# A change to a kernel

A Trainium2 kernel in Tile for eight cores. Each change is traced through the code before it is run; then its result is given, and at the end why.

## The inputs

From the reference program:

~~~python
D_MODEL = 1024
BATCH = 1
SEQ = 2048
DEPTH = 1
CHUNK = 64
Q_BLOCK = 128
N_MIXERS = 3
D_FF = 4 * D_MODEL
EPS = 1e-6
A_HEADS = 8
A_HEAD_DIM = D_MODEL // (2 * A_HEADS)
A_V_DIM = 2 * A_HEAD_DIM
POOL_WINDOWS = (2, 4, 8, 16)
POOL_GROUP = D_MODEL // len(POOL_WINDOWS)
C_HEADS = 8
C_HEAD_DIM = D_MODEL // C_HEADS
C_KV_HEADS = 2
IDX_HEADS = 8
IDX_DIM = 64
TOPK_MAX = 256
C_SPLIT_SIZES = (C_HEADS * C_HEAD_DIM, C_KV_HEADS * C_HEAD_DIM, C_KV_HEADS * C_HEAD_DIM,
                 IDX_HEADS * IDX_DIM, IDX_DIM, IDX_HEADS)
C_IN = sum(C_SPLIT_SIZES)
kernel_name = "hybrid_diffattn_pool_dsa_trunk"
_drawn_inputs = setup_float32
def setup_float32(seed: int = 0) -> dict:
    key = jax.random.key(0)
    ks = jax.random.split(key, 24)
    f32 = jnp.float32
    nA, nB, nC = _n_layers_of(0), _n_layers_of(1), _n_layers_of(2)
    def w(k, shape, fan_in, gain=1.0):
        return jax.random.normal(k, shape, f32) * (gain * fan_in ** -0.5)
    def g(k, shape):
        return 1.0 + 0.02 * jax.random.normal(k, shape, f32)
    def lam(k, shape):
        return 0.1 * jax.random.normal(k, shape, f32)
    return {
        "x": jax.random.normal(ks[0], (BATCH, SEQ, D_MODEL), f32),
        "norm1_g": g(ks[1], (DEPTH, D_MODEL)),
        "norm2_g": g(ks[2], (DEPTH, D_MODEL)),
        "a_w_in": w(ks[3], (nA, D_MODEL, 3 * D_MODEL), D_MODEL),
        "a_q_norm_g": g(ks[4], (nA, A_HEAD_DIM)),
        "a_k_norm_g": g(ks[5], (nA, A_HEAD_DIM)),
        "a_lambda_q1": lam(ks[6], (nA, A_HEAD_DIM)),
        "a_lambda_k1": lam(ks[7], (nA, A_HEAD_DIM)),
        "a_lambda_q2": lam(ks[8], (nA, A_HEAD_DIM)),
        "a_lambda_k2": lam(ks[9], (nA, A_HEAD_DIM)),
        "a_subln_g": g(ks[10], (nA, A_V_DIM)),
        "a_w_out": w(ks[11], (nA, A_HEADS * A_V_DIM, D_MODEL), A_HEADS * A_V_DIM, 0.5),
        "b_w_group": w(ks[12], (nB, len(POOL_WINDOWS), POOL_GROUP, POOL_GROUP), POOL_GROUP),
        "b_scale": g(ks[13], (nB, D_MODEL)),
        "c_w_in": w(ks[14], (nC, D_MODEL, C_IN), D_MODEL),
        "c_q_norm_g": g(ks[15], (nC, C_HEAD_DIM)),
        "c_k_norm_g": g(ks[16], (nC, C_HEAD_DIM)),
        "c_w_out": w(ks[17], (nC, C_HEADS * C_HEAD_DIM, D_MODEL), C_HEADS * C_HEAD_DIM, 0.5),
        "mlp_w1": w(ks[18], (DEPTH, D_MODEL, D_FF), D_MODEL),
        "mlp_w2": w(ks[19], (DEPTH, D_FF, D_MODEL), D_FF, 0.5),
    }
def setup_float32(seed=0):
    import zlib
    import numpy as np
    out = dict(_drawn_inputs(seed))
    spreads = {}
    factors = {'norm1_g': 3.651,
     'norm2_g': 4.854,
     'a_q_norm_g': 7.743,
     'a_k_norm_g': 6.673,
     'a_lambda_q1': 5.427,
     'a_lambda_k2': 8.0,
     'a_subln_g': 6.43}
    for name, (base, spread) in spreads.items():
        noise = np.random.default_rng([zlib.crc32(name.encode()), seed]).standard_normal(out[name].shape)
        drawn = base * np.exp(spread * noise) if base else spread * noise
        out[name] = __import__('jax').numpy.asarray(drawn.astype(out[name].dtype))
    for name, factor in factors.items():
        out[name] = (out[name] * factor).astype(out[name].dtype)
    return out
def setup_inputs():
    return {k: jnp.asarray(v).astype(jnp.bfloat16) for k, v in setup_float32(0).items()}
~~~

## The kernel

This version passes the check below.

~~~python
from contextlib import ExitStack
import concourse.bass as bass
import concourse.tile as tile
from concourse import mybir
from concourse.kernels.custom_comms.mesh import (
    tile_mesh_allgather_device,
    tile_mesh_alltoall_device,
)
from concourse.masks import make_identity
F32 = mybir.dt.float32
BF = mybir.dt.bfloat16
FH = mybir.dt.float16
AF = mybir.ActivationFunctionType
OP = mybir.AluOpType
AX = mybir.AxisListType
GROUPS = [list(range(8))]
EPS = 1e-6
NEG = -1.0e30
BOUND = 32.0
BOUND_BITS = 0x42000000
PBUFS = 16
def input_shard_spec():
    return {}
def slow_attention(nc, sp, psS, psA, psT, qkv, ident, gqk, gsub, epsc, cvec, slow):
    qT = sp.tile([128, 2048], FH, name="qT_s")
    kT = sp.tile([128, 2048], FH, name="kT_s")
    v = sp.tile([128, 16, 128], BF, name="v_s")
    maskL = sp.tile([128, 128], BF, name="maskL")
    maskR = sp.tile([128, 128], BF, name="maskR")
    nc.vector.memset(maskL[:], 0.0)
    nc.vector.memset(maskR[:], 0.0)
    for r in (0, 64):
        nc.vector.memset(maskL[r : r + 1, 0:64], 1.0)
        nc.vector.memset(maskR[r : r + 1, 64:128], NEG)
    for c in range(4):
        qkv(c, sp, psA, psT, qT, kT, v, gqk)
    for i in range(16):
        W = (i + 1) * 128
        nch = (W + 511) // 512
        S = [sp.tile([128, 2048], F32, name="S", bufs=2) for m in range(2)]
        cm = sp.tile([128, 2, 4], F32, name="cm")
        for c in range(nch):
            w = min(512, W - c * 512)
            last = c == nch - 1
            ps = psS.tile([128, 2, 512], F32, name="s")
            for m in range(2):
                r = slice(m * 64, m * 64 + 64)
                nc.tensor.matmul(
                    ps[:, m, 0:w], lhsT=qT[r, i * 128 : (i + 1) * 128], rhs=kT[r, c * 512 : c * 512 + w],
                    start=True, stop=True, skip_group_check=True,
                )
            if last:
                for m in range(2):
                    r = slice(m * 64, m * 64 + 64)
                    nc.tensor.matmul(
                        ps[:, m, w - 128 : w], lhsT=maskL[r, :], rhs=maskR[r, :], start=False, stop=True,
                        skip_group_check=True,
                    )
            for m in range(2):
                nc.vector.tensor_scalar(
                    out=S[m][:, c * 512 : c * 512 + w], in0=ps[:, m, 0:w], scalar1=1.0, scalar2=-3.0e38,
                    op0=OP.mult, op1=OP.max, accum_out=cm[:, m, c : c + 1],
                )
        nm = sp.tile([128, 2], F32, name="nm")
        nc.vector.tensor_reduce(out=nm[:], in_=cm[:, :, 0:nch], op=OP.max, axis=AX.X, negate=True)
        P = [sp.tile([128, 2048], BF, name="P_s", bufs=2) for m in range(2)]
        l = sp.tile([128, 2], F32, name="l")
        for m in range(2):
            nc.scalar.activation(
                out=P[m][:, 0:W], in_=S[m][:, 0:W], func=AF.Exp, bias=nm[:, m : m + 1], scale=1.0,
                accum_out=l[:, m : m + 1],
            )
        rr = sp.tile([128, 2], F32, name="rr")
        nc.vector.reciprocal(out=rr[:], in_=l[:])
        nc.vector.tensor_tensor(out=rr[:], in0=rr[:], in1=cvec[:], op=OP.mult)
        dg = sp.tile([128, 2, 128], BF, name="dg")
        for m in range(2):
            nc.vector.tensor_scalar(
                out=dg[:, m, :], in0=ident[:], scalar1=rr[:, m : m + 1], scalar2=None, op0=OP.mult
            )
        po = psA.tile([128, 512], F32, name="acc")
        for c in range(nch):
            nk = min(4, i + 1 - c * 4)
            pt = psT.tile([128, 4, 128], F32, name="pt")
            for j in range(nk):
                for m in range(2):
                    nc.tensor.matmul(
                        pt[:, j, :], lhsT=P[m][:, (c * 4 + j) * 128 : (c * 4 + j + 1) * 128], rhs=dg[:, m, :],
                        start=m == 0, stop=m == 1,
                    )
            pd = sp.tile([128, 4, 128], BF, name="pd")
            nc.scalar.copy(out=pd[:, 0:nk, :], in_=pt[:, 0:nk, :])
            for j in range(nk):
                nc.tensor.matmul(
                    po[:, 0:128], lhsT=pd[:, j, :], rhs=v[:, c * 4 + j, :],
                    start=c == 0 and j == 0, stop=c * 4 + j == i,
                )
        junk = sp.tile([128, 128], BF, name="junk")
        os_ = sp.tile([128, 4], F32, name="os")
        nc.scalar.activation(out=junk[:], in_=po[:, 0:128], func=AF.Square, accum_out=os_[:, 0:1])
        nc.scalar.activation(out=os_[:, 1:2], in_=os_[:, 0:1], func=AF.Ln, scale=1.0 / 128, bias=epsc[:])
        nc.scalar.activation(out=os_[:, 2:3], in_=os_[:, 1:2], func=AF.Exp, scale=-0.5)
        on = sp.tile([128, 128], BF, name="on_s")
        nc.vector.tensor_scalar(out=on[:], in0=po[:, 0:128], scalar1=os_[:, 2:3], scalar2=None, op0=OP.mult)
        pot = psT.tile([128, 128], BF, name="pt")
        nc.tensor.transpose(pot[:], on[:], ident[:])
        nc.vector.tensor_scalar(out=slow[:, i, :], in0=pot[:], scalar1=gsub[:], scalar2=None, op0=OP.mult)
def kernel(tc, ins, outs):
    nc = tc.nc
    x = ins["x"][0]
    w_in = ins["a_w_in"][0].rearrange("(t p) f -> p t f", p=128)
    w_out = ins["a_w_out"][0].rearrange("(t p) f -> p t f", p=128)
    w1d = ins["mlp_w1"][0].rearrange("(t p) f -> p t f", p=128)
    w2d = ins["mlp_w2"][0].rearrange("(t p) f -> p t f", p=128)
    out = outs[0][0]
    es = ExitStack()
    pid = nc.scalar.partition_id()
    with es:
        cp = es.enter_context(tc.sbuf_pool(name="const", bufs=1))
        wp = es.enter_context(tc.sbuf_pool(name="wts", bufs=1))
        qes = ExitStack()
        qp = qes.enter_context(tc.sbuf_pool(name="qkv", bufs=1))
        nc.scalar.preload_act_table_set("natural_log_exp_and_others")
        xT = qp.tile([128, 8, 2048], BF, name="xT")
        for a, b in ((0, 256), (256, 512), (512, 1024), (1024, 1536), (1536, 2048)):
            nc.sync.dma_start_transpose(out=xT[:, :, a:b], in_=x[a:b, :])
        g1 = cp.tile([128, 8], BF, name="g1")
        nc.scalar.dma_start(out=g1[:], in_=ins["norm1_g"][0].rearrange("(t p) -> p t", p=128))
        gr = cp.tile([128, 2, 64], BF, name="gr")
        nc.scalar.dma_start(out=gr[:, 0, :], in_=ins["a_q_norm_g"][0].partition_broadcast(128))
        nc.scalar.dma_start(out=gr[:, 1, :], in_=ins["a_k_norm_g"][0].partition_broadcast(128))
        wq = qp.tile([128, 8, 512], BF, name="xsq", bufs=1)
        ws = qp.tile([128, 8, 384], FH, name="ws")
        for j in range(3):
            nc.scalar.dma_start(
                out=wq[:, :, j * 128 : (j + 1) * 128],
                in_=w_in[:, :, bass.ds(pid * 128 + j * 1024, 128)],
            )
        gq = cp.tile([128, 1], BF, name="gq")
        gk = cp.tile([128, 1], BF, name="gk")
        for half in range(2):
            sl = slice(half * 64, half * 64 + 64)
            nc.gpsimd.dma_start(out=gq[sl, :], in_=ins["a_q_norm_g"].rearrange("o p -> p o"))
            nc.gpsimd.dma_start(out=gk[sl, :], in_=ins["a_k_norm_g"].rearrange("o p -> p o"))
        gs = cp.tile([128, 1], BF, name="gs")
        nc.gpsimd.dma_start(out=gs[:], in_=ins["a_subln_g"].rearrange("o p -> p o"))
        lq = cp.tile([128, 4, 64], BF, name="lq")
        for j, n in enumerate(("a_lambda_q1", "a_lambda_k1", "a_lambda_q2", "a_lambda_k2")):
            nc.gpsimd.dma_start(out=lq[:, j, :], in_=ins[n][0].partition_broadcast(128))
        g2 = cp.tile([128, 1024], BF, name="g2")
        nc.sync.dma_start(out=g2[:], in_=ins["norm2_g"][0].partition_broadcast(128))
        xres = cp.tile([128, 2, 1024], BF, name="xres")
        for p in range(2):
            nc.scalar.dma_start(
                out=xres[:, p, :], in_=x[bass.ds(pid * 128 + p * 1024, 128), :]
            )
        ident = cp.tile([128, 128], BF, name="ident")
        make_identity(nc, ident[:])
        identh = cp.tile([128, 128], FH, name="identh")
        nc.vector.tensor_copy(out=identh[:], in_=ident[:])
        ones = cp.tile([128, 1], BF, name="ones")
        nc.vector.memset(ones[:], 1.0)
        epsc = cp.tile([128, 1], F32, name="epsc")
        nc.vector.memset(epsc[:], EPS)
        gp = cp.tile([128, 64], F32, name="gp")
        nc.vector.tensor_tensor(out=gp[:], in0=gr[:, 0, :], in1=gr[:, 1, :], op=OP.mult)
        bnd = cp.tile([128, 6], F32, name="bnd")
        nc.vector.tensor_reduce(out=bnd[:, 0:1], in_=gp[:], op=OP.max, axis=AX.X)
        nc.vector.tensor_reduce(out=bnd[:, 1:2], in_=gp[:], op=OP.min, axis=AX.X)
        nc.vector.scalar_tensor_tensor(
            out=bnd[:, 2:3], in0=bnd[:, 1:2], scalar=-1.0, in1=bnd[:, 0:1], op0=OP.mult, op1=OP.max
        )
        nc.vector.tensor_scalar(out=bnd[:, 2:3], in0=bnd[:, 2:3], scalar1=8.0, scalar2=None, op0=OP.mult)
        rv = nc.values_load(bnd[0:1, 2:3].bitcast(mybir.dt.int32), skip_runtime_bounds_check_because="only compared")
        safe = cp.tile([128, 1], F32, name="safe")
        nc.vector.tensor_scalar(out=safe[:], in0=bnd[:, 2:3], scalar1=BOUND, scalar2=None, op0=OP.is_le)
        nbound = cp.tile([128, 1], F32, name="nbound")
        nc.vector.scalar_tensor_tensor(
            out=nbound[:], in0=bnd[:, 2:3], scalar=-1.0, in1=safe[:], op0=OP.mult, op1=OP.mult
        )
        slow = cp.tile([128, 16, 128], BF, name="slow")
        nc.gpsimd.memset(slow[:], 0.0)
        gqk = cp.tile([128, 1], F32, name="gqk")
        nc.vector.tensor_tensor(out=gqk[:], in0=gq[:], in1=gk[:], op=OP.mult)
        nc.vector.tensor_scalar(out=gqk[:], in0=gqk[:], scalar1=0.125, scalar2=None, op0=OP.mult)
        gqks = cp.tile([128, 1], F32, name="gqks")
        nc.vector.tensor_tensor(out=gqks[:], in0=gqk[:], in1=safe[:], op=OP.mult)
        gsub = cp.tile([128, 1], F32, name="gsub")
        nc.vector.tensor_scalar(out=gsub[:], in0=gs[:], scalar1=0.8, scalar2=None, op0=OP.mult)
        gsubs = cp.tile([128, 1], F32, name="gsubs")
        nc.vector.tensor_tensor(out=gsubs[:], in0=gsub[:], in1=safe[:], op=OP.mult)
        lprod = cp.tile([128, 2, 64], F32, name="lprod")
        lsum = cp.tile([128, 2], F32, name="lsum")
        lqv = lq[:].rearrange("p (a b) d -> p a b d", b=2)
        nc.vector.tensor_tensor(out=lprod[:], in0=lqv[:, :, 0, :], in1=lqv[:, :, 1, :], op=OP.mult)
        nc.vector.tensor_reduce(out=lsum[:], in_=lprod[:], op=OP.add, axis=AX.X)
        lexp = cp.tile([128, 2], F32, name="lexp")
        nc.scalar.activation(out=lexp[:], in_=lsum[:], func=AF.Exp)
        cvec = cp.tile([128, 2], F32, name="cvec")
        nc.vector.memset(cvec[:], 1.0)
        nc.vector.scalar_tensor_tensor(
            out=cvec[:, 1:2], in0=lexp[:, 1:2], scalar=-0.2, in1=lexp[:, 0:1],
            op0=OP.add, op1=OP.subtract,
        )
        g1f = cp.tile([128, 8], F32, name="g1f")
        nc.vector.tensor_copy(out=g1f[:], in_=g1[:])
        for t in range(8):
            nc.vector.tensor_scalar(
                out=ws[:, t, :], in0=wq[:, t, 0:384], scalar1=g1f[:, t : t + 1], scalar2=None, op0=OP.mult
            )
        def qkv(c, sb, psA, psT, qT, kT, v, qscale):
            xsq = sb.tile([128, 8, 512], BF, name="xsq", bufs=1)
            xc = xT[:, :, c * 512 : (c + 1) * 512]
            nc.gpsimd.tensor_tensor(out=xsq[:, 0:2, :], in0=xc[:, 0:2, :], in1=xc[:, 0:2, :], op=OP.mult)
            nc.vector.tensor_tensor(out=xsq[:, 2:8, :], in0=xc[:, 2:8, :], in1=xc[:, 2:8, :], op=OP.mult)
            nc.vector.tensor_tensor(out=xsq[:, 4:8, :], in0=xsq[:, 4:8, :], in1=xsq[:, 0:4, :], op=OP.add)
            nc.vector.tensor_tensor(out=xsq[:, 6:8, :], in0=xsq[:, 6:8, :], in1=xsq[:, 4:6, :], op=OP.add)
            raw = sb.tile([128, 4, 384], F32, name="raw", bufs=2)
            ssq = sb.tile([128, 4, 4], F32, name="ssq", bufs=2)
            for t in range(4):
                i = c * 4 + t
                ps = psA.tile([128, 512], F32, name="acc")
                for d in range(8):
                    nc.tensor.matmul(
                        ps[:, 0:384], lhsT=xT[:, d, i * 128 : (i + 1) * 128], rhs=ws[:, d, :],
                        start=d == 0, stop=d == 7,
                    )
                nc.scalar.copy(out=raw[:, t, :], in_=ps[:, 0:384])
                sq = sb.tile([128, 256], BF, name="sq", bufs=2)
                nc.scalar.activation(out=sq[:], in_=ps[:, 0:256], func=AF.Square)
                nc.vector.tensor_reduce(
                    out=ssq[:, t, :], in_=sq[:].rearrange("p (a b) -> p a b", b=64), op=OP.add, axis=AX.X
                )
            px = psT.tile([128, 512], F32, name="pt")
            for t in range(4):
                for d in range(2):
                    nc.tensor.matmul(
                        px[:, t : t + 1], lhsT=xsq[:, 6 + d, t * 128 : (t + 1) * 128], rhs=ones[:],
                        start=d == 0, stop=d == 1,
                    )
            st = sb.tile([128, 4, 5], F32, name="st", bufs=2)
            nc.vector.tensor_scalar(
                out=st[:, :, 4], in0=px[:, 0:4], scalar1=1.0 / 1024, scalar2=EPS, op0=OP.mult, op1=OP.add
            )
            em = sb.tile([128, 4, 1], F32, name="em", bufs=2)
            nc.vector.tensor_scalar(out=em[:], in0=st[:, :, 4:5], scalar1=EPS, scalar2=None, op0=OP.mult)
            nc.vector.scalar_tensor_tensor(
                out=st[:, :, 0:4], in0=ssq[:], scalar=1.0 / 64, in1=em[:].broadcast_to([128, 4, 4]),
                op0=OP.mult, op1=OP.add,
            )
            lnst = sb.tile([128, 20], F32, name="lnst", bufs=2)
            rs = sb.tile([128, 4, 5], F32, name="rs", bufs=2)
            nc.scalar.activation(out=lnst[:], in_=st[:].rearrange("p a b -> p (a b)"), func=AF.Ln)
            nc.scalar.activation(out=rs[:].rearrange("p a b -> p (a b)"), in_=lnst[:], func=AF.Exp, scale=-0.5)
            pq = psT.tile([128, 2, 512], FH, name="pt")
            for t in range(4):
                i = c * 4 + t
                qk = sb.tile([128, 4, 64], FH, name="qk", bufs=2)
                nc.vector.tensor_tensor(
                    out=qk[:], in0=raw[:, t, 0:256].rearrange("p (a b) -> p a b", b=64),
                    in1=rs[:, t, 0:4].unsqueeze(2).broadcast_to([128, 4, 64]), op=OP.mult,
                )
                nc.gpsimd.tensor_scalar(
                    out=v[:, i, 0:128], in0=raw[:, t, 256:384], scalar1=rs[:, t, 4:5], scalar2=None, op0=OP.mult
                )
                qkf = qk[:].rearrange("p a b -> p (a b)")
                nc.tensor.transpose(pq[:, 0, t * 128 : (t + 1) * 128], qkf[:, 0:128], identh[:])
                nc.tensor.transpose(pq[:, 1, t * 128 : (t + 1) * 128], qkf[:, 128:256], identh[:])
            nc.vector.tensor_scalar(
                out=qT[:, c * 512 : (c + 1) * 512], in0=pq[:, 0, :], scalar1=qscale[:], scalar2=None, op0=OP.mult
            )
            nc.vector.tensor_copy(out=kT[:, c * 512 : (c + 1) * 512], in_=pq[:, 1, :])
        with tc.If(rv > BOUND_BITS):
            with ExitStack() as ss:
                sp = ss.enter_context(tc.sbuf_pool(name="slow1", bufs=1, side="right"))
                psS = ss.enter_context(tc.psum_pool(name="slowS", bufs=2))
                psA = ss.enter_context(tc.psum_pool(name="slowA", bufs=2))
                psT = ss.enter_context(tc.psum_pool(name="slowT", bufs=2))
                slow_attention(nc, sp, psS, psA, psT, qkv, ident, gqk, gsub, epsc, cvec, slow)
        at = qes.enter_context(tc.sbuf_pool(name="attn1", bufs=1, side="right"))
        psS = es.enter_context(tc.psum_pool(name="psS", bufs=2))
        psA = es.enter_context(tc.psum_pool(name="psA", bufs=2))
        psT = es.enter_context(tc.psum_pool(name="psT", bufs=2))
        qT = at.tile([128, 2048], FH, name="qT")
        kT = at.tile([128, 2048], FH, name="kT")
        vx = at.tile([128, 16, 132], BF, name="vx")
        nc.gpsimd.memset(vx[:, :, 128:129], 1.0)
        stages = [at.tile([128, 8, 128], BF, name=f"stage{p}") for p in range(2)]
        recv = [cp.tile([128, 8, 128], BF, name=f"recv{p}") for p in range(2)]
        P = {}
        def scores(g):
            for j in range(4 * g + 4):
                off = max(0, j - 4 * g) * 128
                ps = psS.tile([128, 2, 512], F32, name="s")
                for m in range(2):
                    r = slice(m * 64, m * 64 + 64)
                    nc.tensor.matmul(
                        ps[:, m, off:512], lhsT=kT[r, j * 128 : (j + 1) * 128],
                        rhs=qT[r, g * 512 + off : (g + 1) * 512],
                        start=True, stop=True, skip_group_check=True,
                    )
                pt = at.tile([128, 2, 512], BF, name="P", bufs=PBUFS)
                nc.scalar.activation(
                    out=pt[:, :, off:512], in_=ps[:, :, off:512], func=AF.Exp, bias=nbound[:], scale=1.0
                )
                if j >= 4 * g:
                    nc.vector.memset(pt[64:128, :, off : off + 64], 0.0)
                P[g, j] = pt
        def values(g):
            o = at.tile([128, 4, 128], F32, name="o", bufs=2)
            for t in range(4):
                i = 4 * g + t
                po = psA.tile([128, 512], F32, name="acc")
                for m in range(2):
                    for j in range(i + 1):
                        nc.tensor.matmul(
                            po[:, m * 132 : m * 132 + 129], lhsT=P[g, j][:, m, t * 128 : (t + 1) * 128],
                            rhs=vx[:, j, 0:129], start=j == 0, stop=j == i,
                        )
                pv = po[:, 0:264].rearrange("p (a b) -> p a b", b=132)
                rl = at.tile([128, 2], F32, name="rl", bufs=2)
                nc.vector.reciprocal(out=rl[:], in_=pv[:, :, 128])
                o1 = at.tile([128, 128], F32, name="o1", bufs=2)
                nc.vector.tensor_scalar(
                    out=o1[:], in0=pv[:, 1, 0:128], scalar1=rl[:, 1:2], scalar2=cvec[:, 1:2],
                    op0=OP.mult, op1=OP.mult,
                )
                nc.vector.scalar_tensor_tensor(
                    out=o[:, t, :], in0=pv[:, 0, 0:128], scalar=rl[:, 0:1], in1=o1[:], op0=OP.mult, op1=OP.add
                )
            osq = at.tile([128, 4, 128], F32, name="osq", bufs=1)
            nc.gpsimd.tensor_tensor(out=osq[:], in0=o[:], in1=o[:], op=OP.mult)
            ost = at.tile([128, 3, 4], F32, name="ost", bufs=2)
            nc.vector.tensor_reduce(out=ost[:, 0, :], in_=osq[:], op=OP.add, axis=AX.X)
            nc.scalar.activation(out=ost[:, 1, :], in_=ost[:, 0, :], func=AF.Ln, scale=1.0 / 128, bias=epsc[:])
            nc.scalar.activation(out=ost[:, 2, :], in_=ost[:, 1, :], func=AF.Exp, scale=-0.5)
            on = at.tile([128, 4, 128], BF, name="on", bufs=2)
            nc.vector.tensor_tensor(
                out=on[:], in0=o[:], in1=ost[:, 2, :].unsqueeze(2).broadcast_to([128, 4, 128]), op=OP.mult
            )
            pot = psT.tile([128, 4, 128], BF, name="pt")
            for t in range(4):
                nc.tensor.transpose(pot[:, t, :], on[:, t, :], ident[:])
            t0 = g % 2 * 4
            nc.vector.scalar_tensor_tensor(
                out=stages[g // 2][:, t0 : t0 + 4, :], in0=pot[:], scalar=gsubs[:],
                in1=slow[:, 4 * g : 4 * g + 4, :], op0=OP.mult, op1=OP.add,
            )
        wo = wp.tile([128, 8, 1024], BF, name="wo")
        w1 = [wp.tile([128, 8, 2048], BF, name="w1a"), None]
        chain = []
        def load(out, in_):
            d = nc.sync.dma_start(out=out, in_=in_)
            if len(chain) >= 2:
                tc.add_manual_dep(
                    d.ins, chain[-2].ins.name,
                    mybir.DependencyInfo(mybir.DependencyClass.Sync, mybir.DependencyReason.DATA),
                    reason="few weight loads in flight",
                )
            chain.append(d)
        for j in range(4):
            load(wo[:, j * 2 : j * 2 + 2, :], w_out[:, j * 2 : j * 2 + 2, :])
        for j in range(8):
            load(w1[0][:, j, :], w1d[:, j, 0:2048])
        def qkv_(c):
            qkv(c, qp, psA, psT, qT, kT, vx, gqks)
        qkv_(0)
        scores(0)
        qkv_(1)
        scores(1)
        values(0)
        qkv_(2)
        values(1)
        tile_mesh_alltoall_device(tc, recv[0][:], stages[0][:], replica_groups=GROUPS)
        scores(2)
        qkv_(3)
        scores(3)
        values(2)
        values(3)
        tile_mesh_alltoall_device(tc, recv[1][:], stages[1][:], replica_groups=GROUPS)
        qes.close()
        wp2 = es.enter_context(tc.sbuf_pool(name="wts2", bufs=1, reuse_waits="tile"))
        mp = es.enter_context(tc.sbuf_pool(name="mlp", bufs=1, side="right", reuse_waits="tile"))
        w1[1] = wp2.tile([128, 8, 2048], BF, name="w1b")
        w2 = [wp2.tile([128, 16, 1024], BF, name="w2a"), mp.tile([128, 16, 1024], BF, name="w2b")]
        for j in range(8):
            load(w1[1][:, j, :], w1d[:, j, 2048:4096])
        for j in range(16):
            load(w2[j // 8][:, j % 8 * 2 : j % 8 * 2 + 2, :], w2d[:, j * 2 : j * 2 + 2, :])
        uT = [mp.tile([128, 8, 128], BF, name=f"uT{p}") for p in range(2)]
        hs = [mp.tile([128, 1024], F32, name=f"hs{p}") for p in range(2)]
        def outproj(p):
            h = hs[p]
            for c in range(2):
                py = psA.tile([128, 512], F32, name="acc")
                for t in range(8):
                    nc.tensor.matmul(
                        py[:], lhsT=recv[p][:, t, :], rhs=wo[:, t, c * 512 : (c + 1) * 512],
                        start=t == 0, stop=t == 7,
                    )
                nc.vector.tensor_tensor(
                    out=h[:, c * 512 : (c + 1) * 512], in0=py[:], in1=xres[:, p, c * 512 : (c + 1) * 512], op=OP.add
                )
            u = mp.tile([128, 1024], BF, name="u", bufs=2)
            hst = mp.tile([128, 4], F32, name="hst", bufs=2)
            nc.scalar.activation(out=u[:], in_=h[:], func=AF.Square, accum_out=hst[:, 0:1])
            nc.scalar.activation(out=hst[:, 1:2], in_=hst[:, 0:1], func=AF.Ln, scale=1.0 / 1024, bias=epsc[:])
            nc.scalar.activation(out=hst[:, 2:3], in_=hst[:, 1:2], func=AF.Exp, scale=-0.5)
            nc.vector.scalar_tensor_tensor(
                out=u[:], in0=h[:], scalar=hst[:, 2:3], in1=g2[:], op0=OP.mult, op1=OP.mult
            )
            pu = psT.tile([128, 8, 128], BF, name="pt")
            for t in range(8):
                nc.tensor.transpose(pu[:, t, :], u[:, t * 128 : (t + 1) * 128], ident[:])
            nc.vector.tensor_copy(out=uT[p][:], in_=pu[:])
        def mlp1(p):
            hT = mp.tile([128, 32, 128], BF, name="hT", bufs=2)
            for f in range(4):
                ph = psS.tile([128, 2, 512], F32, name="s")
                phv = ph[:].rearrange("p a (b c) -> p (a b) c", c=128)
                for j in range(8):
                    ff = f * 8 + j
                    for t in range(8):
                        nc.tensor.matmul(
                            phv[:, j, :], lhsT=w1[ff // 16][:, t, ff % 16 * 128 : (ff % 16 + 1) * 128],
                            rhs=uT[p][:, t, :], start=t == 0, stop=t == 7,
                        )
                rl2 = mp.tile([128, 8, 128], BF, name="rl2", bufs=2)
                nc.scalar.activation(out=rl2[:], in_=phv, func=AF.Relu)
                nc.vector.tensor_tensor(out=hT[:, f * 8 : f * 8 + 8, :], in0=rl2[:], in1=rl2[:], op=OP.mult)
            return hT
        def mlp2(p, hT):
            for c in range(2):
                py = psA.tile([128, 512], F32, name="acc")
                for ff in range(32):
                    nc.tensor.matmul(
                        py[:], lhsT=hT[:, ff, :], rhs=w2[ff // 16][:, ff % 16, c * 512 : (c + 1) * 512],
                        start=ff == 0, stop=ff == 31,
                    )
                ot = mp.tile([128, 512], BF, name="ot", bufs=2)
                nc.vector.tensor_tensor(out=ot[:], in0=py[:], in1=hs[p][:, c * 512 : (c + 1) * 512], op=OP.add)
                every = mp.tile([128, 8, 512], BF, name="every", bufs=1)
                tile_mesh_allgather_device(
                    tc, every[:], ot[:], "R p f -> S p R f", replica_groups=GROUPS
                )
                nc.sync.dma_start(
                    out=out[p * 1024 : (p + 1) * 1024, c * 512 : (c + 1) * 512].rearrange(
                        "(r p) f -> p r f", p=128
                    ),
                    in_=every[:],
                )
        outproj(0)
        hT0 = mlp1(0)
        outproj(1)
        mlp2(0, hT0)
        mlp2(1, mlp1(1))
~~~

## The check

Each version is built for the chip and then run in the instruction-level simulator with its race detector on. The run must end, and the outputs must be finite and agree with the reference within bounds. A version can fail by a data race, a semaphore race, a deadlock, NaN or inf, wrong values, a read of memory that it has not written, or a refusal by the build. The simulator fills memory that was never written with NaN and refuses most reads of bytes that still belong to an earlier tile. Tile gives a tile its slot at its first write; tiles of one tag take their slots in the order in which the code first writes them, while other ready work may be reordered; a deadlock over slots is found when the kernel is built.

## Change 1, to the kernel above

~~~diff
--- before.py
+++ after.py
@@ -16,95 +16,9 @@
 GROUPS = [list(range(8))]
 EPS = 1e-6
 NEG = -1.0e30
-BOUND = 32.0
-BOUND_BITS = 0x42000000
-PBUFS = 16
+PBUFS = 18
 def input_shard_spec():
     return {}
-def slow_attention(nc, sp, psS, psA, psT, qkv, ident, gqk, gsub, epsc, cvec, slow):
-    qT = sp.tile([128, 2048], FH, name="qT_s")
-    kT = sp.tile([128, 2048], FH, name="kT_s")
-    v = sp.tile([128, 16, 128], BF, name="v_s")
-    maskL = sp.tile([128, 128], BF, name="maskL")
-    maskR = sp.tile([128, 128], BF, name="maskR")
-    nc.vector.memset(maskL[:], 0.0)
-    nc.vector.memset(maskR[:], 0.0)
-    for r in (0, 64):
-        nc.vector.memset(maskL[r : r + 1, 0:64], 1.0)
-        nc.vector.memset(maskR[r : r + 1, 64:128], NEG)
-    for c in range(4):
-        qkv(c, sp, psA, psT, qT, kT, v, gqk)
-    for i in range(16):
-        W = (i + 1) * 128
-        nch = (W + 511) // 512
-        S = [sp.tile([128, 2048], F32, name="S", bufs=2) for m in range(2)]
-        cm = sp.tile([128, 2, 4], F32, name="cm")
-        for c in range(nch):
-            w = min(512, W - c * 512)
-            last = c == nch - 1
-            ps = psS.tile([128, 2, 512], F32, name="s")
-            for m in range(2):
-                r = slice(m * 64, m * 64 + 64)
-                nc.tensor.matmul(
-                    ps[:, m, 0:w], lhsT=qT[r, i * 128 : (i + 1) * 128], rhs=kT[r, c * 512 : c * 512 + w],
-                    start=True, stop=True, skip_group_check=True,
-                )
-            if last:
-                for m in range(2):
-                    r = slice(m * 64, m * 64 + 64)
-                    nc.tensor.matmul(
-                        ps[:, m, w - 128 : w], lhsT=maskL[r, :], rhs=maskR[r, :], start=False, stop=True,
-                        skip_group_check=True,
-                    )
-            for m in range(2):
-                nc.vector.tensor_scalar(
-                    out=S[m][:, c * 512 : c * 512 + w], in0=ps[:, m, 0:w], scalar1=1.0, scalar2=-3.0e38,
-                    op0=OP.mult, op1=OP.max, accum_out=cm[:, m, c : c + 1],
-                )
-        nm = sp.tile([128, 2], F32, name="nm")
-        nc.vector.tensor_reduce(out=nm[:], in_=cm[:, :, 0:nch], op=OP.max, axis=AX.X, negate=True)
-        P = [sp.tile([128, 2048], BF, name="P_s", bufs=2) for m in range(2)]
-        l = sp.tile([128, 2], F32, name="l")
-        for m in range(2):
-            nc.scalar.activation(
-                out=P[m][:, 0:W], in_=S[m][:, 0:W], func=AF.Exp, bias=nm[:, m : m + 1], scale=1.0,
-                accum_out=l[:, m : m + 1],
-            )
-        rr = sp.tile([128, 2], F32, name="rr")
-        nc.vector.reciprocal(out=rr[:], in_=l[:])
-        nc.vector.tensor_tensor(out=rr[:], in0=rr[:], in1=cvec[:], op=OP.mult)
-        dg = sp.tile([128, 2, 128], BF, name="dg")
-        for m in range(2):
-            nc.vector.tensor_scalar(
-                out=dg[:, m, :], in0=ident[:], scalar1=rr[:, m : m + 1], scalar2=None, op0=OP.mult
-            )
-        po = psA.tile([128, 512], F32, name="acc")
-        for c in range(nch):
-            nk = min(4, i + 1 - c * 4)
-            pt = psT.tile([128, 4, 128], F32, name="pt")
-            for j in range(nk):
-                for m in range(2):
-                    nc.tensor.matmul(
-                        pt[:, j, :], lhsT=P[m][:, (c * 4 + j) * 128 : (c * 4 + j + 1) * 128], rhs=dg[:, m, :],
-                        start=m == 0, stop=m == 1,
-                    )
-            pd = sp.tile([128, 4, 128], BF, name="pd")
-            nc.scalar.copy(out=pd[:, 0:nk, :], in_=pt[:, 0:nk, :])
-            for j in range(nk):
-                nc.tensor.matmul(
-                    po[:, 0:128], lhsT=pd[:, j, :], rhs=v[:, c * 4 + j, :],
-                    start=c == 0 and j == 0, stop=c * 4 + j == i,
-                )
-        junk = sp.tile([128, 128], BF, name="junk")
-        os_ = sp.tile([128, 4], F32, name="os")
-        nc.scalar.activation(out=junk[:], in_=po[:, 0:128], func=AF.Square, accum_out=os_[:, 0:1])
-        nc.scalar.activation(out=os_[:, 1:2], in_=os_[:, 0:1], func=AF.Ln, scale=1.0 / 128, bias=epsc[:])
-        nc.scalar.activation(out=os_[:, 2:3], in_=os_[:, 1:2], func=AF.Exp, scale=-0.5)
-        on = sp.tile([128, 128], BF, name="on_s")
-        nc.vector.tensor_scalar(out=on[:], in0=po[:, 0:128], scalar1=os_[:, 2:3], scalar2=None, op0=OP.mult)
-        pot = psT.tile([128, 128], BF, name="pt")
-        nc.tensor.transpose(pot[:], on[:], ident[:])
-        nc.vector.tensor_scalar(out=slow[:, i, :], in0=pot[:], scalar1=gsub[:], scalar2=None, op0=OP.mult)
 def kernel(tc, ins, outs):
     nc = tc.nc
     x = ins["x"][0]
@@ -126,9 +40,6 @@
             nc.sync.dma_start_transpose(out=xT[:, :, a:b], in_=x[a:b, :])
         g1 = cp.tile([128, 8], BF, name="g1")
         nc.scalar.dma_start(out=g1[:], in_=ins["norm1_g"][0].rearrange("(t p) -> p t", p=128))
-        gr = cp.tile([128, 2, 64], BF, name="gr")
-        nc.scalar.dma_start(out=gr[:, 0, :], in_=ins["a_q_norm_g"][0].partition_broadcast(128))
-        nc.scalar.dma_start(out=gr[:, 1, :], in_=ins["a_k_norm_g"][0].partition_broadcast(128))
         wq = qp.tile([128, 8, 512], BF, name="xsq", bufs=1)
         ws = qp.tile([128, 8, 384], FH, name="ws")
         for j in range(3):
@@ -160,35 +71,23 @@
         nc.vector.tensor_copy(out=identh[:], in_=ident[:])
         ones = cp.tile([128, 1], BF, name="ones")
         nc.vector.memset(ones[:], 1.0)
+        maskL = cp.tile([128, 128], BF, name="maskL")
+        maskR = cp.tile([128, 128], BF, name="maskR")
+        sel = cp.tile([128, 128], BF, name="sel")
+        nc.gpsimd.memset(maskL[:], 0.0)
+        nc.gpsimd.memset(maskR[:], 0.0)
+        nc.gpsimd.memset(sel[:], 0.0)
+        for r in (0, 64):
+            nc.gpsimd.memset(maskL[r : r + 1, 0:64], 1.0)
+            nc.gpsimd.memset(maskR[r : r + 1, 64:128], NEG)
+            nc.gpsimd.memset(sel[r : r + 1, :], 1.0)
         epsc = cp.tile([128, 1], F32, name="epsc")
         nc.vector.memset(epsc[:], EPS)
-        gp = cp.tile([128, 64], F32, name="gp")
-        nc.vector.tensor_tensor(out=gp[:], in0=gr[:, 0, :], in1=gr[:, 1, :], op=OP.mult)
-        bnd = cp.tile([128, 6], F32, name="bnd")
-        nc.vector.tensor_reduce(out=bnd[:, 0:1], in_=gp[:], op=OP.max, axis=AX.X)
-        nc.vector.tensor_reduce(out=bnd[:, 1:2], in_=gp[:], op=OP.min, axis=AX.X)
-        nc.vector.scalar_tensor_tensor(
-            out=bnd[:, 2:3], in0=bnd[:, 1:2], scalar=-1.0, in1=bnd[:, 0:1], op0=OP.mult, op1=OP.max
-        )
-        nc.vector.tensor_scalar(out=bnd[:, 2:3], in0=bnd[:, 2:3], scalar1=8.0, scalar2=None, op0=OP.mult)
-        rv = nc.values_load(bnd[0:1, 2:3].bitcast(mybir.dt.int32), skip_runtime_bounds_check_because="only compared")
-        safe = cp.tile([128, 1], F32, name="safe")
-        nc.vector.tensor_scalar(out=safe[:], in0=bnd[:, 2:3], scalar1=BOUND, scalar2=None, op0=OP.is_le)
-        nbound = cp.tile([128, 1], F32, name="nbound")
-        nc.vector.scalar_tensor_tensor(
-            out=nbound[:], in0=bnd[:, 2:3], scalar=-1.0, in1=safe[:], op0=OP.mult, op1=OP.mult
-        )
-        slow = cp.tile([128, 16, 128], BF, name="slow")
-        nc.gpsimd.memset(slow[:], 0.0)
         gqk = cp.tile([128, 1], F32, name="gqk")
         nc.vector.tensor_tensor(out=gqk[:], in0=gq[:], in1=gk[:], op=OP.mult)
         nc.vector.tensor_scalar(out=gqk[:], in0=gqk[:], scalar1=0.125, scalar2=None, op0=OP.mult)
-        gqks = cp.tile([128, 1], F32, name="gqks")
-        nc.vector.tensor_tensor(out=gqks[:], in0=gqk[:], in1=safe[:], op=OP.mult)
         gsub = cp.tile([128, 1], F32, name="gsub")
         nc.vector.tensor_scalar(out=gsub[:], in0=gs[:], scalar1=0.8, scalar2=None, op0=OP.mult)
-        gsubs = cp.tile([128, 1], F32, name="gsubs")
-        nc.vector.tensor_tensor(out=gsubs[:], in0=gsub[:], in1=safe[:], op=OP.mult)
         lprod = cp.tile([128, 2, 64], F32, name="lprod")
         lsum = cp.tile([128, 2], F32, name="lsum")
         lqv = lq[:].rearrange("p (a b) d -> p a b d", b=2)
@@ -208,15 +107,24 @@
             nc.vector.tensor_scalar(
                 out=ws[:, t, :], in0=wq[:, t, 0:384], scalar1=g1f[:, t : t + 1], scalar2=None, op0=OP.mult
             )
-        def qkv(c, sb, psA, psT, qT, kT, v, qscale):
-            xsq = sb.tile([128, 8, 512], BF, name="xsq", bufs=1)
+        at = qes.enter_context(tc.sbuf_pool(name="attn1", bufs=1, side="right"))
+        pes = ExitStack()
+        psM = pes.enter_context(tc.psum_pool(name="psM", bufs=2))
+        psS = pes.enter_context(tc.psum_pool(name="psS", bufs=2))
+        psA = pes.enter_context(tc.psum_pool(name="psA", bufs=2))
+        qT = at.tile([128, 2048], FH, name="qT")
+        kT = at.tile([128, 2048], FH, name="kT")
+        vx = at.tile([128, 16, 132], BF, name="vx")
+        nc.gpsimd.memset(vx[:, :, 128:129], 1.0)
+        def qkv(c):
+            xsq = qp.tile([128, 8, 512], BF, name="xsq", bufs=1)
             xc = xT[:, :, c * 512 : (c + 1) * 512]
-            nc.gpsimd.tensor_tensor(out=xsq[:, 0:2, :], in0=xc[:, 0:2, :], in1=xc[:, 0:2, :], op=OP.mult)
-            nc.vector.tensor_tensor(out=xsq[:, 2:8, :], in0=xc[:, 2:8, :], in1=xc[:, 2:8, :], op=OP.mult)
+            nc.gpsimd.tensor_tensor(out=xsq[:, 0:3, :], in0=xc[:, 0:3, :], in1=xc[:, 0:3, :], op=OP.mult)
+            nc.vector.tensor_tensor(out=xsq[:, 3:8, :], in0=xc[:, 3:8, :], in1=xc[:, 3:8, :], op=OP.mult)
             nc.vector.tensor_tensor(out=xsq[:, 4:8, :], in0=xsq[:, 4:8, :], in1=xsq[:, 0:4, :], op=OP.add)
             nc.vector.tensor_tensor(out=xsq[:, 6:8, :], in0=xsq[:, 6:8, :], in1=xsq[:, 4:6, :], op=OP.add)
-            raw = sb.tile([128, 4, 384], F32, name="raw", bufs=2)
-            ssq = sb.tile([128, 4, 4], F32, name="ssq", bufs=2)
+            raw = qp.tile([128, 4, 384], F32, name="raw", bufs=2)
+            ssq = qp.tile([128, 4, 4], F32, name="ssq", bufs=2)
             for t in range(4):
                 i = c * 4 + t
                 ps = psA.tile([128, 512], F32, name="acc")
@@ -226,69 +134,89 @@
                         start=d == 0, stop=d == 7,
                     )
                 nc.scalar.copy(out=raw[:, t, :], in_=ps[:, 0:384])
-                sq = sb.tile([128, 256], BF, name="sq", bufs=2)
+                sq = qp.tile([128, 256], BF, name="sq", bufs=2)
                 nc.scalar.activation(out=sq[:], in_=ps[:, 0:256], func=AF.Square)
                 nc.vector.tensor_reduce(
                     out=ssq[:, t, :], in_=sq[:].rearrange("p (a b) -> p a b", b=64), op=OP.add, axis=AX.X
                 )
-            px = psT.tile([128, 512], F32, name="pt")
+            px = psA.tile([128, 512], F32, name="acc")
             for t in range(4):
                 for d in range(2):
                     nc.tensor.matmul(
                         px[:, t : t + 1], lhsT=xsq[:, 6 + d, t * 128 : (t + 1) * 128], rhs=ones[:],
                         start=d == 0, stop=d == 1,
                     )
-            st = sb.tile([128, 4, 5], F32, name="st", bufs=2)
+            st = qp.tile([128, 4, 5], F32, name="st", bufs=2)
             nc.vector.tensor_scalar(
                 out=st[:, :, 4], in0=px[:, 0:4], scalar1=1.0 / 1024, scalar2=EPS, op0=OP.mult, op1=OP.add
             )
-            em = sb.tile([128, 4, 1], F32, name="em", bufs=2)
+            em = qp.tile([128, 4, 1], F32, name="em", bufs=2)
             nc.vector.tensor_scalar(out=em[:], in0=st[:, :, 4:5], scalar1=EPS, scalar2=None, op0=OP.mult)
             nc.vector.scalar_tensor_tensor(
                 out=st[:, :, 0:4], in0=ssq[:], scalar=1.0 / 64, in1=em[:].broadcast_to([128, 4, 4]),
                 op0=OP.mult, op1=OP.add,
             )
-            lnst = sb.tile([128, 20], F32, name="lnst", bufs=2)
-            rs = sb.tile([128, 4, 5], F32, name="rs", bufs=2)
+            lnst = qp.tile([128, 20], F32, name="lnst", bufs=2)
+            rs = qp.tile([128, 4, 5], F32, name="rs", bufs=2)
             nc.scalar.activation(out=lnst[:], in_=st[:].rearrange("p a b -> p (a b)"), func=AF.Ln)
             nc.scalar.activation(out=rs[:].rearrange("p a b -> p (a b)"), in_=lnst[:], func=AF.Exp, scale=-0.5)
-            pq = psT.tile([128, 2, 512], FH, name="pt")
+            pq = psA.tile([128, 2, 512], FH, name="acc")
             for t in range(4):
                 i = c * 4 + t
-                qk = sb.tile([128, 4, 64], FH, name="qk", bufs=2)
+                qk = qp.tile([128, 4, 64], FH, name="qk", bufs=2)
                 nc.vector.tensor_tensor(
                     out=qk[:], in0=raw[:, t, 0:256].rearrange("p (a b) -> p a b", b=64),
                     in1=rs[:, t, 0:4].unsqueeze(2).broadcast_to([128, 4, 64]), op=OP.mult,
                 )
                 nc.gpsimd.tensor_scalar(
-                    out=v[:, i, 0:128], in0=raw[:, t, 256:384], scalar1=rs[:, t, 4:5], scalar2=None, op0=OP.mult
+                    out=vx[:, i, 0:128], in0=raw[:, t, 256:384], scalar1=rs[:, t, 4:5], scalar2=None, op0=OP.mult
                 )
                 qkf = qk[:].rearrange("p a b -> p (a b)")
                 nc.tensor.transpose(pq[:, 0, t * 128 : (t + 1) * 128], qkf[:, 0:128], identh[:])
                 nc.tensor.transpose(pq[:, 1, t * 128 : (t + 1) * 128], qkf[:, 128:256], identh[:])
             nc.vector.tensor_scalar(
-                out=qT[:, c * 512 : (c + 1) * 512], in0=pq[:, 0, :], scalar1=qscale[:], scalar2=None, op0=OP.mult
+                out=qT[:, c * 512 : (c + 1) * 512], in0=pq[:, 0, :], scalar1=gqk[:], scalar2=None, op0=OP.mult
             )
             nc.vector.tensor_copy(out=kT[:, c * 512 : (c + 1) * 512], in_=pq[:, 1, :])
-        with tc.If(rv > BOUND_BITS):
-            with ExitStack() as ss:
-                sp = ss.enter_context(tc.sbuf_pool(name="slow1", bufs=1, side="right"))
-                psS = ss.enter_context(tc.psum_pool(name="slowS", bufs=2))
-                psA = ss.enter_context(tc.psum_pool(name="slowA", bufs=2))
-                psT = ss.enter_context(tc.psum_pool(name="slowT", bufs=2))
-                slow_attention(nc, sp, psS, psA, psT, qkv, ident, gqk, gsub, epsc, cvec, slow)
-        at = qes.enter_context(tc.sbuf_pool(name="attn1", bufs=1, side="right"))
-        psS = es.enter_context(tc.psum_pool(name="psS", bufs=2))
-        psA = es.enter_context(tc.psum_pool(name="psA", bufs=2))
-        psT = es.enter_context(tc.psum_pool(name="psT", bufs=2))
-        qT = at.tile([128, 2048], FH, name="qT")
-        kT = at.tile([128, 2048], FH, name="kT")
-        vx = at.tile([128, 16, 132], BF, name="vx")
-        nc.gpsimd.memset(vx[:, :, 128:129], 1.0)
         stages = [at.tile([128, 8, 128], BF, name=f"stage{p}") for p in range(2)]
         recv = [cp.tile([128, 8, 128], BF, name=f"recv{p}") for p in range(2)]
         P = {}
+        mT = {}
+        def maxes(g):
+            nq = at.tile([128, 4, 128], BF, name="nq", bufs=2)
+            nc.gpsimd.memset(nq[:], 0.0)
+            for t in range(4):
+                i = 4 * g + t
+                W = (i + 1) * 128
+                nch = (W + 511) // 512
+                cm = at.tile([128, 2, 4], F32, name="cm", bufs=2)
+                for c in range(nch):
+                    w = min(512, W - c * 512)
+                    ps = [psM.tile([128, 512], F32, name="mx") for m in range(2)]
+                    for m in range(2):
+                        r = slice(m * 64, m * 64 + 64)
+                        nc.tensor.matmul(
+                            ps[m][:, 0:w], lhsT=qT[r, i * 128 : (i + 1) * 128], rhs=kT[r, c * 512 : c * 512 + w],
+                            start=True, stop=True, skip_group_check=True,
+                        )
+                    if c == nch - 1:
+                        for m in range(2):
+                            r = slice(m * 64, m * 64 + 64)
+                            nc.tensor.matmul(
+                                ps[m][:, w - 128 : w], lhsT=maskL[r, :], rhs=maskR[r, :], start=False, stop=True,
+                                skip_group_check=True,
+                            )
+                    for m in range(2):
+                        nc.vector.tensor_reduce(out=cm[:, m, c : c + 1], in_=ps[m][:, 0:w], op=OP.max, axis=AX.X)
+                nqv = nq[:, t, :].rearrange("p (a b) -> p a b", b=64)[:, :, 0]
+                nc.vector.tensor_reduce(out=nqv, in_=cm[:, :, 0:nch], op=OP.max, axis=AX.X, negate=True)
+            pm = psA.tile([128, 4, 128], BF, name="acc")
+            for t in range(4):
+                nc.tensor.transpose(pm[:, t, :], nq[:, t, :], ident[:])
+            mT[g] = at.tile([128, 4, 128], BF, name="mT", bufs=2)
+            nc.scalar.copy(out=mT[g][:], in_=pm[:])
         def scores(g):
+            mr = mT[g][:].rearrange("p a b -> p (a b)")
             for j in range(4 * g + 4):
                 off = max(0, j - 4 * g) * 128
                 ps = psS.tile([128, 2, 512], F32, name="s")
@@ -297,12 +225,16 @@
                     nc.tensor.matmul(
                         ps[:, m, off:512], lhsT=kT[r, j * 128 : (j + 1) * 128],
                         rhs=qT[r, g * 512 + off : (g + 1) * 512],
-                        start=True, stop=True, skip_group_check=True,
+                        start=True, stop=False, skip_group_check=True,
+                    )
+                for m in range(2):
+                    r = slice(m * 64, m * 64 + 64)
+                    nc.tensor.matmul(
+                        ps[:, m, off:512], lhsT=sel[r, :], rhs=mr[r, off:512],
+                        start=False, stop=True, skip_group_check=True,
                     )
                 pt = at.tile([128, 2, 512], BF, name="P", bufs=PBUFS)
-                nc.scalar.activation(
-                    out=pt[:, :, off:512], in_=ps[:, :, off:512], func=AF.Exp, bias=nbound[:], scale=1.0
-                )
+                nc.scalar.activation(out=pt[:, :, off:512], in_=ps[:, :, off:512], func=AF.Exp)
                 if j >= 4 * g:
                     nc.vector.memset(pt[64:128, :, off : off + 64], 0.0)
                 P[g, j] = pt
@@ -338,13 +270,12 @@
             nc.vector.tensor_tensor(
                 out=on[:], in0=o[:], in1=ost[:, 2, :].unsqueeze(2).broadcast_to([128, 4, 128]), op=OP.mult
             )
-            pot = psT.tile([128, 4, 128], BF, name="pt")
+            pot = psA.tile([128, 4, 128], BF, name="acc")
             for t in range(4):
                 nc.tensor.transpose(pot[:, t, :], on[:, t, :], ident[:])
             t0 = g % 2 * 4
-            nc.vector.scalar_tensor_tensor(
-                out=stages[g // 2][:, t0 : t0 + 4, :], in0=pot[:], scalar=gsubs[:],
-                in1=slow[:, 4 * g : 4 * g + 4, :], op0=OP.mult, op1=OP.add,
+            nc.vector.tensor_scalar(
+                out=stages[g // 2][:, t0 : t0 + 4, :], in0=pot[:], scalar1=gsub[:], scalar2=None, op0=OP.mult
             )
         wo = wp.tile([128, 8, 1024], BF, name="wo")
         w1 = [wp.tile([128, 8, 2048], BF, name="w1a"), None]
@@ -362,23 +293,31 @@
             load(wo[:, j * 2 : j * 2 + 2, :], w_out[:, j * 2 : j * 2 + 2, :])
         for j in range(8):
             load(w1[0][:, j, :], w1d[:, j, 0:2048])
-        def qkv_(c):
-            qkv(c, qp, psA, psT, qT, kT, vx, gqks)
-        qkv_(0)
+        def a2a(p):
+            tile_mesh_alltoall_device(tc, recv[p][:], stages[p][:], replica_groups=GROUPS)
+        qkv(0)
+        maxes(0)
+        qkv(1)
         scores(0)
-        qkv_(1)
+        maxes(1)
+        values(0)
+        qkv(2)
         scores(1)
-        values(0)
-        qkv_(2)
+        maxes(2)
         values(1)
-        tile_mesh_alltoall_device(tc, recv[0][:], stages[0][:], replica_groups=GROUPS)
+        qkv(3)
         scores(2)
-        qkv_(3)
+        a2a(0)
+        maxes(3)
+        values(2)
         scores(3)
-        values(2)
         values(3)
-        tile_mesh_alltoall_device(tc, recv[1][:], stages[1][:], replica_groups=GROUPS)
+        a2a(1)
         qes.close()
+        pes.close()
+        psS = es.enter_context(tc.psum_pool(name="psH", bufs=2, reuse_waits="tile"))
+        psA = es.enter_context(tc.psum_pool(name="psY", bufs=2, reuse_waits="tile"))
+        psT = es.enter_context(tc.psum_pool(name="psU", bufs=2, reuse_waits="tile"))
         wp2 = es.enter_context(tc.sbuf_pool(name="wts2", bufs=1, reuse_waits="tile"))
         mp = es.enter_context(tc.sbuf_pool(name="mlp", bufs=1, side="right", reuse_waits="tile"))
         w1[1] = wp2.tile([128, 8, 2048], BF, name="w1b")
~~~

### Trace

1. The hunks, in order.
- The constants `BOUND` and `BOUND_BITS` and the function `slow_attention` go; `PBUFS` becomes 18.
- The load of `gr` goes.
- `maskL`, `maskR` and `sel` appear in pool `const`, written by gpsimd. `gp`, `bnd`, `rv`, `safe`, `nbound`, `slow`, `gqks` and `gsubs` go.
- `at`, `psM`, `psS`, `psA`, `qT`, `kT` and `vx` are made before `qkv`; the pool `psT` of the attention phase goes.
- `qkv` splits its squares 3:5, puts `px` and `pq` on tag "acc", and scales by `gqk`.
- The `tc.If` block goes.
- `maxes(g)` is new: tags "mx", "cm", "nq", "mT", and `pm` on "acc".
- `scores` adds a `sel` x `mr` matmul, and its Exp loses the bias.
- `values` puts `pot` on "acc" and scales by `gsub`.
- The call order changes. `pes.close()` is followed by pools `psH`, `psY` and `psU`.

2. PSUM space. A partition has 8 banks of 2 KiB. `psM` takes 2x1 banks, `psS` 2x2 and `psA` 2x1, which is 8. `pq` holds 2x512x2 = 2048 bytes, one bank. After `pes.close()` the new pools take 4+2+2 = 8, with `reuse_waits="tile"`. The sum fits exactly.

3. SBUF space, roughly. `at` grows by 4 KiB for P, 2 for `nq` and 2 for `mT`; `slow` gives back 4 KiB in `const`, and the masks take 768 bytes. Attention phase: about 61 KiB in `qkv`, 66 in `attn1`, 48 in `wts` and 13 in `const`, near 188 of about 208. Closed.

4. Does any tag deadlock? P: `scores(0)` takes 4 and `values(0)` frees them; `scores(1)` takes 8, freed by `values(1)`; `scores(2)` takes 12, freed by `values(2)`; `scores(3)` takes 16. At most 16 must be live at once, against 18. Each "mx" pair takes both slots, and its two `tensor_reduce` reads free them before the next pair. On "acc", `ps`, `px`, `pq`, `pm`, `po` and `pot` are each read out without needing a later "acc" tile. No cycle.

5. Squares in `qkv`. gpsimd writes 0:3, vector writes 3:8. The add `xsq[:, 4:8] + xsq[:, 0:4]` reads all eight, then 6:8 takes 4:6. Slices 6 and 7 together hold the whole sum. Closed by Tile's tracked dependencies.

6. Are the new operands written first, in legal forms? `maskL` and `maskR` are zeroed whole, then rows 0 and 64 are set; `sel` likewise. `nq` is zeroed, and `nqv` takes columns 0 and 64 of each t. The transpose puts the two negated maxima on partitions 0 and 64 of `mT`. In `scores`, `sel[r, :]` has ones only on the first row of each half, so every key row receives -max of its query. `cm[:, :, 0:nch]` is written for c = 0..nch-1. GpSimd touches no PSUM. All bytes have writers.

7. Accumulation bits. In `maxes` each map has its own bank: `start=True` covers 0:w, then `start=False` adds on w-128:w. For i=0, w=128; for i=5, W=768, so c=1 has w=256; for i=15, W=2048, so c=3 has w=512. In `scores`, `ps[:, m, off:512]` is one bank per m, and both matmuls of m use the same half of the rows. The Trainium skill's PSUM page says a matmul without `first_mm` adds where the bit is set, and it is set on exactly those columns. Closed.

8. Does the bf16 maximum harm the result? The reduce is a max, not a sum, so nothing accumulates in low precision. A maximum near 200 rounds by up to 0.5. The same constant enters every key of the query, both numerator and the ones column of `vx`, and cancels in `rl`. Visible exponents stay at or below about 0.5 there.

9. Is every element entering Exp bounded by that max? The mask is added in `maxes` only: `maskL[r, :]`, `maskR[r, :]` exclude keys 64..127 of the diagonal block for queries 0..63. `scores` adds no mask. It runs `nc.scalar.activation(out=pt[:, :, off:512], in_=ps[:, :, off:512], func=AF.Exp)` over the diagonal block too, and only then `nc.vector.memset(pt[64:128, :, off : off + 64], 0.0)`. So the masked quarter receives exp(s - visible max) with nothing holding it below zero.

10. How large can it get? The gains are multiplied by 7.743 and 6.673, product 51.7. With q and k normalised to rms 1 over 64 dimensions, the dot has spread 8, times 0.125 gives 1, times 51.7 gives about 52. fp32 and bf16 Exp overflow near 88.7, which is about 1.7 spreads.
For g=0, j=0, queries 0..63 see 64 keys and have 64 masked ones. Each maximum is about 2.4 spreads with deviation about 0.43, so their difference has deviation near 0.6. An excess of 1.7 is about 2.85 deviations, some 0.3 percent of rows. There are 64 queries x 2 maps x 8 cores = 1024 rows, so a few rows are expected to overflow. For j=1 the visible set is 192 keys and the chance falls well below that; for j=15 it is negligible.

11. Does anything stop the inf? The removed code had two guards: `slow_attention` added `NEG` to the scores before its Exp, and the fast path had `gqks` and `nbound` at zero when the bound exceeded 32. Both went. The memset on 64:128, off:off+64 is ordered after the activation and replaces the inf before `values` reads P. The output would therefore stay finite. Yet the inf is written to SBUF by the activation, and the check names inf on the way.

12. The rest. `values` reads P[g, j] after the memset; `pot` in bf16 takes 1 KiB. `a2a(0)` follows `values(0)` and `values(1)`, and `a2a(1)` follows `values(2)` and `values(3)`. `psS` and `psA` are rebound after their last attention use. `psT` is first needed in `outproj`, after `psU` exists.

13. Weighing. Space, slots, bits and ordering close. The remaining fault is the unmasked Exp in the diagonal blocks: its arguments pass 88.7 in a few rows with these inputs, on every schedule. The forecast is an inf on the way, met first in the attention Exp of g=0. The doubt is that the memset erases it before any read, so a check on consumed values alone would let the kernel through.

Verdict before the run: it produces NaN or inf (chance of passing: 36 in 100).

### Result

The version produced NaN or inf.

~~~text
concourse.bass_interp.WorkerFailure: Worker process crashed during simulation: 4 (exit code 1), 6 (exit code 1), 7 (exit code 1)
Worker 4 raised bass_rust.NonfiniteError: dt.float32@s_467_set:[[1024, 128], [1, 1024]]_acted has 1 nonfinite elements, 0.000762939453125%
(The other workers' errors are in this exception's `raised`, and on stderr.)
~~~

## Trying a fix

Steps 9 and 10 found it: 0.000762939453125% is 1 of 128 x 1024 elements in worker 4's tensor, the full-width Exp that among diagonal blocks only j = 4g has, likely g = 0. `scores` needs the `NEG` of `maxes` in PSUM before Exp; the later memset cannot supply it.

~~~diff
--- before.py
+++ after.py
@@ -234,4 +234,11 @@
                         start=False, stop=True, skip_group_check=True,
                     )
+                if j >= 4 * g:
+                    for m in range(2):
+                        r = slice(m * 64, m * 64 + 64)
+                        nc.tensor.matmul(
+                            ps[:, m, off : off + 128], lhsT=maskR[r, :], rhs=maskL[r, :],
+                            start=False, stop=True, skip_group_check=True,
+                        )
                 pt = at.tile([128, 2, 512], BF, name="P", bufs=PBUFS)
                 nc.scalar.activation(out=pt[:, :, off:512], in_=ps[:, :, off:512], func=AF.Exp)
~~~

With `maskR` stationary and `maskL` moving, keys 64..127 get -1e30 for queries 0..63 of each diagonal block, so Exp gives 0; the other sums gain 0. The columns were written by `start=True` in the same bank and row half. No tile or slot is added. The remaining risk is a later fault in the new pools after `pes.close()`, or in the bounds on values, which the crash hid. Chance of passing: 86 in 100.

The patched version passed the check.

The pass confirms that the unbounded masked quarter was the fault and that no later one hid behind it in this check; the patched version was not run on a chip. The patch cures it, since Exp now receives about -1e30 there. It costs two more matmuls per diagonal block, 32 in all, and leaves `nc.vector.memset(pt[64:128, :, off : off + 64], 0.0)` redundant. The likely g = 0 stays unproven.

## Why change 1 failed

The deciding rule comes from the message: the result of an activation must be finite when it is produced, even if a later write replaces it. Before the change `slow_attention` added `NEG` in PSUM ahead of its maximum and its Exp, and in the fast path `gqks` and `nbound` were zero once the bound passed 32, so both Exps were bounded.

On a chip only the checker objects: `nc.vector.memset(pt[64:128, :, off : off + 64], 0.0)` overwrites exactly the elements that can overflow before `values` reads them (not run).

The trace in hindsight. The forecast was right, for the right cause. Steps 9 to 11 decided it, and the result settles the doubt left in step 13, since the check objects at the activation itself.

Step 8's "Visible exponents stay at or below about 0.5 there" holds for its own "near 200", which lies in 128 to 256, where bf16 spacing is 1 and rounding at most 0.5. It does not extend to a maximum above 256, which rounds by up to 1. The cancellation stands in both ranges.

Step 10's "a few rows are expected to overflow" is a statistical estimate, not a run of the inputs; workers 4, 6 and 7 crashed. Step 3's total is rough; the build accepted it, and the patched version, which adds no tile, ran to the end with the same pools.

To carry over. When a mask moves from before an Exp to a memset after it, check whether the subtracted maximum also covers the masked scores; if it does not, test their excess against the overflow point with the input gains.
